# A change to a kernel

A Trainium2 kernel in raw Bass for eight cores. Each change is traced through the code before it is run; then its result is given, and at the end why.

## The inputs

From the reference program:

~~~python
D_MODEL = 2048
BATCH = 4
SEQ = 2048
DEPTH = 2
DEC_BATCH = 32
DEC_SEQ = 16
PAST_LEN = 1024
Q_BLOCK = 128
HEAD_DIM = 128
FOX_HEADS = 8
SB_HEADS = 8
FOX_WIDTH = FOX_HEADS * HEAD_DIM
SB_WIDTH = SB_HEADS * HEAD_DIM
N_AB = 4 * FOX_WIDTH + 4 * SB_WIDTH + FOX_HEADS
MLP_EXPAND = 2
C_WIDTH = MLP_EXPAND * D_MODEL
C_GROUPS = 16
C_GROUP_DIM = C_WIDTH // C_GROUPS
C_CHUNK = 128
RMS_EPS = 1e-6
LN_EPS = 1e-5
FORGET_BIAS = 2.0
ATTN_SCALE = HEAD_DIM ** -0.5
def setup_inputs(seed: int = 0) -> dict:
    key = jax.random.key(seed)
    ks = jax.random.split(key, 20)
    nrm = lambda k, shape, scale: jax.random.normal(k, shape, jnp.float32) * scale
    kv_shape = (DEC_BATCH, PAST_LEN, FOX_HEADS, HEAD_DIM)
    sb_shape = (DEC_BATCH, PAST_LEN, SB_HEADS, HEAD_DIM)
    return {
        'x_prompt': nrm(ks[0], (BATCH, SEQ, D_MODEL), 1.0),
        'x_sample': nrm(ks[1], (DEC_BATCH, DEC_SEQ, D_MODEL), 1.0),
        'cache_fox_k': nrm(ks[2], kv_shape, 1.0),
        'cache_fox_v': nrm(ks[3], kv_shape, 1.0),
        'cache_fox_logf': jax.nn.log_sigmoid(FORGET_BIAS + nrm(ks[4], (DEC_BATCH, PAST_LEN, FOX_HEADS), 1.0)),
        'cache_sb_k': nrm(ks[5], sb_shape, 1.0),
        'cache_sb_v': nrm(ks[6], sb_shape, 1.0),
        'norm0_g': 1.0 + nrm(ks[7], (D_MODEL,), 0.02),
        'w_in0': nrm(ks[8], (D_MODEL, N_AB), D_MODEL ** -0.5),
        'b_forget': FORGET_BIAS + nrm(ks[9], (FOX_HEADS,), 0.1),
        'w_out0': nrm(ks[10], (FOX_WIDTH + SB_WIDTH, D_MODEL), (FOX_WIDTH + SB_WIDTH) ** -0.5),
        'norm1_g': 1.0 + nrm(ks[11], (D_MODEL,), 0.02),
        'w_in1': nrm(ks[12], (D_MODEL, 3 * C_WIDTH), D_MODEL ** -0.5),
        'sgu_ln_g': 1.0 + nrm(ks[13], (C_WIDTH,), 0.02),
        'sgu_ln_b': nrm(ks[14], (C_WIDTH,), 0.02),
        'w_sp': nrm(ks[15], (C_GROUPS, C_CHUNK, C_CHUNK), C_CHUNK ** -0.5),
        'b_sp': 1.0 + nrm(ks[16], (C_GROUPS, C_CHUNK), 0.1),
        'w_out1': nrm(ks[17], (C_WIDTH, D_MODEL), C_WIDTH ** -0.5),
        'final_g': 1.0 + nrm(ks[18], (D_MODEL,), 0.02),
    }
~~~

## The kernel

This version passes the check below. Parts that the changes do not touch are left out, as marked.

~~~python
import numpy as np
from contextlib import ExitStack
import concourse.bass as bass
import concourse.mybir as mybir
from concourse.bass_utils import run_bass_kernel_spmd
F32 = mybir.dt.float32
BF16 = mybir.dt.bfloat16
F16 = mybir.dt.float16
AF = mybir.ActivationFunctionType
ALU = mybir.AluOpType
AX = mybir.AxisListType
D = 2048
# ... lines 13 to 17 left out
NTOK = 2112
NOWN = 1088
# ... lines 20 to 33 left out
NAT_OWN = tuple(range(8)) + (16,)
# ... lines 35 to 37 left out
PROJ += [("V", 0, i_) for i_ in range(17)] + [("Q", hh_, c_) for hh_ in range(2) for c_ in range(3)]
GATES = [("G", 0, 2), ("G", 1, 2), ("G", 0, 1), ("G", 0, 0), ("G", 1, 1), ("G", 1, 0)]
SLAB_OF = {"K": 0, "O": 0, "V": 1, "Q": 2, "G": 3}
def proj_cols(kind, i):
    if kind in "OV":
        return 256
    if kind in "QG":
        return QCH[i][1] - QCH[i][0]
    return 100 if kind == "X" else 512
def with_gates(tiles):
    total = sum(proj_cols(k, i) for k, a, i in tiles)
    out, done, gates = [], 0, list(GATES)
    for t in tiles:
        while gates and done >= 0.4 * total * (6 - len(gates)) / 6:
            out.append(gates.pop(0))
        out.append(t)
        done += proj_cols(t[0], t[2])
    return out + gates
GROUPS = [(1, 0), (1, 2), (1, 4), (1, 6), (0, 0), (0, 2), (0, 4), (0, 6)]
NSB = 4
SB_ORDER = [(512, pp) for pp in range(7, -1, -1)] + [(0, pp) for pp in range(3, -1, -1)]
FOX_ORDER = [(512, pp) for pp in range(8)] + [(0, pp) for pp in range(4)]
def steps_of(order):
    out = []
    for hh in range(2):
        for k, (base, pp) in enumerate(order):
            out.append(("p", hh, base, pp))
            if k % 6 == 5:
                out.append(("c", 2 * hh + k // 6, 0, 0))
    return out
STEPS = {1: steps_of(SB_ORDER), 0: steps_of(FOX_ORDER)}
NSTEP = 28
def step_lo(base, pp):
    return max(pp * 128, base) - base
def step_cols(st):
    return 512 - step_lo(st[2], st[3]) if st[0] == "p" else 256
TILE = []
PLAN = {}
STREAM_TILE = {}
def gate_chunks(base):
    return (1, 2) if base else (0, 1)
def new_tile(kind, g, a, i):
    TILE.append((kind, g, a, i))
    return ("tile", len(TILE) - 1)
PLAN[-1] = []
first_q_ = [("Q", hh_, c_) for hh_ in range(2) for c_ in range(3)]
for p_ in range(18):
    if p_ < 17:
        PLAN[-1].append(("N", p_))
# ... lines 87 to 89 left out
    if p_ in (5, 9):
        PLAN[-1].append(new_tile("X", 0, 0, (p_ - 5) // 4))
    PLAN[-1].append(new_tile("V", 0, 0, i_))
    if i_ in NAT_OWN:
        PLAN[-1].append(new_tile("O", 0, 0, i_))
    if i_ == 9:
        PLAN[-1].append(new_tile("X", 0, 0, 2))
    if 8 <= i_ <= 13:
        PLAN[-1].append(new_tile(*first_q_[i_ - 8][:1], 0, *first_q_[i_ - 8][1:]))
    if i_ in (13, 14):
        PLAN[-1].append(new_tile("K", 0, i_ - 13, 2))
PLAN[-1] += [("L", 0), new_tile("K", 0, 0, 3), new_tile("K", 0, 1, 3), ("L", 1)]
GATE_OF = {}
# ... lines 103 to 109 stand in the diff
    ev_ = []
    done_ = 0
    upto_ = 0
    for s_ in range(NSTEP + lag_):
        if s_ < NSTEP:
            ev_.append(("Z", s_))
        for part_ in range(2):
            upto_ += weight_[s_] / 2
            while todo_ and done_ < total_ * upto_ / sum(weight_):
                k_, a_, i_ = todo_.pop(0)
                ev_.append(new_tile(k_, g_ if k_ == "G" else g_ + 1, a_, i_))
                done_ += proj_cols(k_, i_)
                if k_ == "G":
                    GATE_OF[g_, a_, i_] = ev_[-1][1]
            if part_ == 0 and s_ + 2 < NSTEP and steps_[s_ + 2][0] == "c":
                for hh_ in range(2):
                    ev_.append(new_tile("T", g_, steps_[s_ + 2][1], hh_))
            if part_ == 0 and not m_ and s_ + 2 < NSTEP and steps_[s_ + 2][0] == "p" and steps_[s_ + 2][3] == 0:
                ev_.append(new_tile("F", g_, steps_[s_ + 2][1], steps_[s_ + 2][2]))
            if part_ == 0 and s_ == NSTEP - 1 and g_ < 7 and GROUPS[g_ + 1][0] == 0:
                ev_.append(new_tile("F", g_ + 1, 0, 512))
            if part_ == 0 and m_ and 1 <= s_ <= NSTEP:
                ev_.append(("C", s_ - 1))
            if part_ == 1 and s_ >= lag_:
                ev_.append(("V", s_ - lag_))
                k_, hh_, b_, pp_ = steps_[s_ - lag_]
                assert all((g_, h_, 2) in GATE_OF for h_ in range(2)) if k_ == "c" else (
# ... lines 137 to 142 stand in the diff
    kind, g, a, i = TILE[T]
# ... lines 144 to 150 stand in the diff
GROUP_END = {}
CACHE_TILE = {}
OUT_TILES = []
GATE_NO = {}
for T_, (k_, g_, a_, i_) in enumerate(TILE):
    if k_ == "X":
        GROUP_END[g_] = max(GROUP_END[g_], T_)
    if k_ in SLAB_OF:
        SLAB_END[4 * g_ + SLAB_OF[k_]] = T_
        if k_ != "G":
            GROUP_END[g_] = T_
    if k_ == "T":
        CACHE_TILE[4 * g_ + a_, i_] = T_
    if k_ == "O" or (k_ == "V" and i_ in NAT_OWN):
        OUT_TILES.append(T_)
    if k_ == "G":
        GATE_NO[T_] = len(GATE_NO)
PROMPT_NO = {}
# ... lines 169 to 171 left out
for g_ in range(8):
    base_g = g_ if g_ < NSB else g_ - NSB
    pn_ = 24 * base_g
    for s_, (k_, hh_, b_, pp_) in enumerate(STEPS[GROUPS[g_][0]]):
        if k_ == "p":
            PROMPT_NO[g_, s_] = pn_
            pn_ += 1
sum_, sum1_, last_ = 0, 0, None
for g_ in range(NSB):
    for s_, (k_, hh_, b_, pp_) in enumerate(STEPS[1]):
        if k_ != "p":
            continue
        PRIOR[g_, s_] = last_
        if pp_ > 0:
            sum_ += 1
            if pp_ < (7 if b_ else 3):
                sum1_ += 1
        SUM_NO[g_, s_] = sum_
        SUM1_NO[g_, s_] = sum1_
        last_ = NSTEP * g_ + s_
# ... lines 192 to 195 left out
SLAB_V1 = 32
assert all(SLAB_END[n_] < SLAB_END[n_ + 1] for n_ in range(31) if n_ % 4 != 3 and n_ > 2)
GATE_TILE = [T_ for T_ in range(len(TILE)) if TILE[T_][0] == "G"]
OUT_NO = {T_: n_ for n_, T_ in enumerate(OUT_TILES)}
STREAM_DONE = [T_ for T_ in range(len(TILE)) if TILE[T_][0] == "S"]
FROW_TILE = {(g_, a_, i_): T_ for T_, (k_, g_, a_, i_) in enumerate(TILE) if k_ == "F"}
# ... lines 202 to 207 stand in the diff
    def din(name, shape):
        return nc.dram_tensor(name, list(shape), F32, kind="ExternalInput").ap()
    def dout(name, shape):
        return nc.dram_tensor(name, list(shape), F32, kind="ExternalOutput").ap()
    xall = din("xall", [NTOK, D])
    ck = [din("cfk", [4096, 1024]), din("csk", [4096, 1024])]
# ... lines 214 to 240 left out
    with st:
        arena = st.enter_context(nc.sbuf_tensor("arena", [128, ARENA // 4], F32))
        banks = [st.enter_context(nc.psum_tensor(f"bank{i}", [128, 512], F32)) for i in range(8)]
        def sem(name):
            return st.enter_context(nc.semaphore(name))
# ... lines 246 to 258 left out
        class Region:
            def __init__(self, top, end=ARENA):
                self.top, self.end = top, end
            def take(self, shape, dt):
# ... lines 263 to 265 left out
                assert self.top <= self.end, (shape, self.top, self.end)
# ... lines 267 to 273 left out
        ones_b = cst_b[:, B_ONES, :]
# ... lines 275 to 290 left out
        mixT = main.take([128, 16, NOWN], BF16)
# ... lines 292 to 295 left out
        KT = [main.take([128, 2, NTOK], BF16) for _ in range(2)]
        mark0 = main.top
        rC = Region(mark0)
        Vg = [rC.take([128, 17, 256], BF16) for _ in range(2)]
# ... lines 300 to 307 left out
        rowg = rC.take([128, 32], F32)
        end_off = rC.top
        ubuf = [rC.take([128, 512], F32) for _ in range(2)]
        abuf = [[rC.take([128, 512], BF16) for _ in range(2)] for _ in range(2)]
        sums_off = rC.top
        spb = [[rC.take([128, 512], F16) for _ in range(2)] for _ in range(2)]
# ... lines 314 to 319 stand in the diff
            raw = Vg[1].rearrange("p a b -> p (a b)") if n == 1 else slab_raw[n % NSLAB]
            if n == 0:
                raw = mixT.rearrange("p a b -> p (a b)")[:, 6 * D:8 * D]
            return raw[:, 0:rows * ncols].rearrange("p (c n) -> p c n", c=rows)
        def wait_slab_used(pool, n):
            if n < SLAB_V1:
                pool.wait_ge(s_pt, SLAB_END[n] + 1)
# ... lines 327 to 339 left out
        def load_first_v(pool):
            src = w_in0.rearrange("(c p) n -> p c n", p=128)
            v = slab_view(1, 16, 264)
            m, h0 = GROUPS[0]
            c0 = m * 4096 + 2048 + h0 * 128
# ... lines 345 to 351 left out
        def load_group_slab(pool, n):
            g, j = divmod(n, 4)
            m, h0 = GROUPS[g]
            slab_load(pool, n, w_in0, m * 4096 + (1024, 2048, 0, 3072)[j] + h0 * 128, 256)
        s_v1 = sem("v1_tile_made")
        s_uz = sem("uz_chunk_made")
        s_pt = sem("proj_tile_made")
# ... lines 359 to 366 left out
        xt = [mixT.rearrange("p a b -> p (a b)")[:, 2 * D * k:2 * D * (k + 1)].bitcast(F32) for k in range(3)]
        xn = [KT[1].rearrange("p a b -> p (a b)")[:, k * D:(k + 1) * D] for k in range(2)]
# ... lines 369 to 440 left out
        def act_norm0(act, p):
            for k in ((0, 1) if p == 0 else (p + 1,)):
# ... lines 443 to 452 left out
                act.activation(out=r, in_=r, func=AF.Ln, scale=1.0 / D, bias=1e-6).then_inc(s_rstd, 1)
                act.wait_ge(s_rstd, 3 * k + 2)
                act.activation(out=r, in_=r, func=AF.Exp, scale=-0.5).then_inc(s_rstd, 1)
        def act_forget(act, part):
            if part == 0:
                act.wait_ge(s_lga, 17)
                for j, (r0, r1, t0, t1) in enumerate(LGP):
                    v = lg[r0:r1, t0:t1, :]
                    act.activation(out=v, in_=v, func=AF.Exp, scale=-1.0).then_inc(s_lge, 1)
                    act.wait_ge(s_lge, 2 * j + 1)
                    act.activation(out=v, in_=v, func=AF.Ln, bias=1.0).then_inc(s_lge, 1)
        def dve_norm0(dve, p):
# ... lines 465 to 468 left out
            for k in ((0, 1) if p == 0 else (p + 1,)):
# ... lines 470 to 473 left out
                dve.tensor_scalar(out=xn[k % 2][0:rows, :], in0=xt[k % 3][0:rows, :], scalar1=ssq[0:rows, k:k + 1],
                                  scalar2=None, op0=ALU.mult).then_inc(s_xn, 1)
# ... lines 476 to 479 left out
            for half in range(2):
                pv3 = bank_bf(3 + (p % 2) * 2 + half).rearrange("p (a b) -> p a b", a=8)
                dve.wait_ge(s_tp, 2 * p + half + 1)
                dve.tensor_tensor(out=hT[:, half * 8:(half + 1) * 8, t0:t0 + rows], in0=pv3[:, :, 0:rows],
                                  in1=gT[:, half * 8:(half + 1) * 8].unsqueeze(2).to_broadcast([128, 8, rows]),
                                  op=ALU.mult).then_inc(s_hT, 1)
        def dve_forget(dve, part):
            if part == 0:
                for j, (r0, r1, t0, t1) in enumerate(LGP):
                    dve.wait_ge(s_lge, 2 * j + 2)
                    dve.tensor_scalar(out=logf[r0:r1, t0:t1, :], in0=lg[r0:r1, t0:t1, :], scalar1=-1.0, scalar2=None,
                                      op0=ALU.mult).then_inc(s_lf, 1)
                dve.wait_ge(s_lf, 2)
                dve.tensor_tensor(out=pair, in0=logf[:, 0:8, :], in1=logf[:, 8:16, :], op=ALU.add).then_inc(s_sp0, 1)
                dve.memset(Spre[:, 0, :], 0.0).then_inc(s_sp0, 1)
                for pp in range(7):
                    dve.wait_ge(s_sp0, 2 + pp)
                    dve.tensor_tensor(out=Spre[:, pp + 1, :], in0=Spre[:, pp, :], in1=pair[:, pp, :],
                                      op=ALU.add).then_inc(s_sp0, 1)
                dve.memset(csuf[:, 7, :], 0.0).then_inc(s_csuf, 1)
                dve.wait_ge(s_clf, 64)
                for t in range(6, -1, -1):
                    dve.wait_ge(s_csuf, 7 - t)
                    dve.tensor_tensor(out=csuf[:, t, :], in0=csuf[:, t + 1, :], in1=clfT[:, t + 1, :], op=ALU.add).then_inc(s_csuf, 1)
# ... lines 504 to 507 left out
            dve.tensor_scalar(out=Fneg, in0=banks[7][:, 0:128].rearrange("p (a b) -> p a b", a=16), scalar1=-1.0,
                              scalar2=None, op0=ALU.mult).then_inc(s_F2, 1)
            dve.wait_ge(s_pG, 1)
            dve.tensor_copy(out=Gsuf, in_=banks[3][:, 0:256].rearrange("p (t n) -> p t n", t=8))
            dve.tensor_scalar(out=Gnew[0:64, :], in0=banks[3][0:64, 256:264], scalar1=-1.0, scalar2=None, op0=ALU.mult
# ... lines 513 to 553 left out
        s_ea = sem("tile_kept_act")
# ... lines 555 to 561 left out
        s_S = sem("sb_running_sum_made")
        s_S1 = sem("sb_running_sum_begun")
        s_c = sem("sb_suffix_summed")
        s_a = sem("sb_weights_made")
        s_v = sem("sb_values_added")
        s_so = sem("sb_out_gated")
        f_z = sem("fox_scores_made")
# ... lines 569 to 575 stand in the diff
        f_gs = sem("fox_stream_out_gated")
        def wait_bank(pe, T):
            if T >= 3:
                if DVE_EV[T - 3]:
                    pe.wait_ge(s_ed, DVE_EV[T - 3])
                if ACT_EV[T - 3]:
                    pe.wait_ge(s_ea, ACT_EV[T - 3])
        def pe_tile(pe, T):
            kind, g, hh, i = TILE[T]
            bk = banks[T % 3]
            wait_bank(pe, T)
            if kind == "T":
# ... lines 588 to 591 left out
                                       identity=ident_b)
                ins.then_inc(s_pt, 1)
                return
            if kind == "F":
                h = GROUPS[g][1] + hh
                for k in range(4):
# ... lines 598 to 603 stand in the diff
                for h in range(2):
                    for k in range(4 if i < 2 else 1):
                        rows, c0 = (128, (4 * h + k) * 128) if i < 2 else (64, h * 64)
                        ins = pe.transpose(out=bank_bf(T % 3)[:, c0:c0 + rows], in_=Knb[k][0:rows, h * 128:(h + 1) * 128],
                                           identity=ident_b[0:rows, 0:rows])
                ins.then_inc(s_pt, 1)
# ... lines 610 to 614 left out
            for c in range(16):
                slab_wait(pe, n, c)
                if kind in "KQG":
                    c0, c1 = KCH[i] if kind == "K" else QCH[i]
                    ins = pe.matmul(out=bk[:, 0:c1 - c0], lhsT=w[:, c, hh * 128:(hh + 1) * 128], rhs=hT[:, c, c0:c1],
                                    start=(c == 0), stop=(c == 15))
                else:
                    rows = tile_rows(i)
                    t0 = tok_col(i)
                    if g == 0 and c == 0:
                        pe.wait_ge(s_hT, 2 * NORM_POS[i] + 2)
                    ins = pe.matmul(out=bk[0:rows, 0:264 if n == 1 else 256], lhsT=hT[:, c, t0:t0 + rows],
                                    rhs=w[:, c, :], start=(c == 0), stop=(c == 15))
# ... lines 628 to 633 stand in the diff
            hg = GROUPS[g][0] * 8 + GROUPS[g][1]
            dve.wait_ge(s_pt, T + 1)
            if kind == "K":
                dve.tensor_copy(out=KT[g % 2][:, hh, i * 512:i * 512 + 512], in_=bk[:, :]).then_inc(s_ed, 1)
            elif kind == "V":
                rows = tile_rows(i)
                if g == 0:
                    dve.tensor_tensor(out=lg[0:rows, i, :], in0=bk[0:rows, 256:264], in1=bfB[0:rows, :], op=ALU.add
                                      ).then_inc(s_lga, 1)
                dve.tensor_copy(out=Vg[g % 2][0:rows, i, :], in_=bk[0:rows, 0:256]).then_inc(s_ed, 1)
            elif kind == "O":
                rows = tile_rows(i)
                dve.tensor_copy(out=Knb[i % 4][0:rows, :], in_=bk[0:rows, 0:256]).then_inc(s_ed, 1)
            elif kind == "X" and i < 2:
                dve.tensor_copy(out=KT[g % 2][:, :, i * 512:i * 512 + 512],
                                in_=bank_bf(T % 3).rearrange("p (h n) -> p h n", h=2)).then_inc(s_ed, 1)
            elif kind == "X":
                dve.tensor_copy(out=KT[g % 2][:, :, 2048:2112],
                                in_=bank_bf(T % 3)[:, 0:128].rearrange("p (h n) -> p h n", h=2)).then_inc(s_ed, 1)
            elif kind == "Q":
                c0, c1 = QCH[i]
                dve.tensor_scalar(out=QT[g % 2][:, hh, c0:c1], in0=bk[:, 0:c1 - c0], scalar1=SCALE, scalar2=None, op0=ALU.mult
                                  ).then_inc(s_ed, 1)
            elif kind == "G":
                c0, c1 = QCH[i]
                dve.wait_ge(s_gs, 3 * GATE_NO[T] + 3)
                dve.tensor_tensor(out=mixT[:, hg + hh, c0:c1], in0=bk[:, 0:c1 - c0], in1=gtmp[:, 0:c1 - c0], op=ALU.mult
                                  ).then_inc(s_ed, 1)
            elif kind == "F":
                k = fox_half(g, hh, i)
                if k == 1:
                    dve.wait_ge(s_S, SUM_TOTAL)
                    dve.wait_ge(s_c, 2 * NSTEP * NSB)
                elif k >= 2:
                    dve.wait_ge(f_t, 2 * FOX_END[k - 2] + 2)
                dve.tensor_copy(out=Frow[k % 2], in_=bk[:, :]).then_inc(s_ed, 1)
# ... lines 670 to 673 left out
        def wait_gates(dve, g, heads, chunks):
            dve.wait_ge(s_ed, max(DVE_EV[GATE_OF[g, hh, c]] for hh in heads for c in chunks))
        def act_tile(act, T):
            kind, g, hh, i = TILE[T]
            bk = banks[T % 3]
            if kind == "G":
                n = QCH[i][1] - QCH[i][0]
                k = 3 * GATE_NO[T]
                act.wait_ge(s_pt, T + 1)
                if k:
                    act.wait_ge(s_ed, DVE_EV[GATE_TILE[GATE_NO[T] - 1]])
                act.activation(out=gtmp[:, 0:n], in_=bk[:, 0:n], func=AF.Exp, scale=-1.0).then_inc(s_gs, 1)
                act.wait_ge(s_gs, k + 1)
# ... lines 687 to 692 stand in the diff
                    wait_stream_done(act, 4 * g + hh - 1)
                act.activation(out=KcT[:, 1, :], in_=bank_bf(T % 3), func=AF.Copy).then_inc(s_ea, 1)
            elif T in OUT_NO:
                n = OUT_NO[T]
                rows = tile_rows(i)
                act.wait_ge(s_pt, T + 1)
# ... lines 699 to 701 left out
                act.activation(out=stg[n % 3][0:rows, :], in_=bk[0:rows, 0:256], func=AF.Copy).then_inc(s_ea, 1)
        def sp_tile(sp, T):
            kind, g, hh, i = TILE[T]
            if T in OUT_NO:
                n = OUT_NO[T]
                rows = tile_rows(i)
                m, h0 = GROUPS[g]
                name = out_names[m][kind == "V"]
                dst = okv[name][i * 128:(i + 1) * 128, :] if i < 8 else okv[name + "_s"]
                sp.wait_ge(s_ea, ACT_EV[T])
                sp.dma_start(out=dst[:, h0 * 128:h0 * 128 + 256], in_=stg[n % 3][0:rows, :]).then_inc(s_stg[n % 3], 16)
        def wait_stream_done(eng, j):
            eng.wait_ge(s_pt, STREAM_DONE[j] + 1)
        def load_cache_k(pool, j):
            g, b = divmod(j, 4)
            m, h0 = GROUPS[g]
            if j:
                pool.wait_ge(s_pt, CACHE_TILE[j - 1, 1] + 1)
            pool.dma_start(out=Kc, in_=ck[m][b * 1024:(b + 1) * 1024, h0 * 128:h0 * 128 + 256].rearrange("(t p) n -> p t n", p=128)
                           ).then_inc(s_kc, 16)
        def load_cache_v(pool, j):
            g, b = divmod(j, 4)
            m, h0 = GROUPS[g]
            if j:
                wait_stream_done(pool, j - 1)
            pool.dma_start(out=Vc, in_=cv[m][b * 1024:(b + 1) * 1024, h0 * 128:h0 * 128 + 256].rearrange("(t p) n -> p t n", p=128)
                           ).then_inc(s_vc, 16)
        def pool_tile(pool, T):
            kind, g, hh, i = TILE[T]
# ... lines 731 to 750 left out
        def wait_values(eng, g, s):
            if STEPS[GROUPS[g][0]][s][0] == "c":
                eng.wait_ge(s_pt, STREAM_TILE[g, s] + 1)
            else:
                eng.wait_ge(s_v if g < NSB else f_v, PROMPT_NO[g, s] + 1)
        def pe_stream_values(pe, g, s, sums):
# ... lines 757 to 774 left out
            ins.then_inc(s_pt, 1)
        def pe_stream_scores(pe, g, b, o0, o1, masks, s_done):
            pe.wait_ge(s_ed, DVE_EV[CACHE_TILE[4 * g + b, 0]])
            pe.wait_ge(s_ea, ACT_EV[CACHE_TILE[4 * g + b, 1]])
# ... lines 779 to 795 left out
        def pe_scores_sb(pe, g, s):
# ... lines 797 to 809 left out
            lo = step_lo(base, pp)
            diag = pp * 128 >= base
            for z in range(2):
                kb = 8 * z + pp
# ... lines 814 to 819 left out
        def act_scores_sb(act, g, s):
# ... lines 821 to 823 left out
            lo, hi, nr = (step_lo(base, pp), 512, 128) if kind == "p" else (0, 256, 64)
# ... lines 825 to 829 left out
            for z, (rows, cs) in enumerate(parts):
# ... lines 831 to 833 left out
                act.activation(out=ubuf[z][0:rows, cs], in_=o[z][0:rows, cs], func=AF.Exp).then_inc(s_e, 1)
            if n >= 2:
                act.wait_ge(s_c, 2 * (n - 1))
                g2, s2 = divmod(n - 2, NSTEP)
                if (g2, s2) in SUM_NO and SUM_NO[g2, s2]:
                    act.wait_ge(s_S, SUM_NO[g2, s2])
            for z, (rows, cs) in enumerate(parts):
                act.wait_ge(s_e, 2 * n + z + 1)
                act.activation(out=spb[n % 2][z][0:rows, cs], in_=ubuf[z][0:rows, cs], func=AF.Ln, bias=1.0).then_inc(s_sp, 1)
        def pool_sum_sb(pool, g, s):
# ... lines 844 to 849 left out
            lo = step_lo(base, pp)
# ... lines 851 to 854 left out
            if SUM_NO[g, s] > 1:
                pool.wait_ge(s_S, SUM_NO[g, s] - 1)
            if k == 0:
                pool.tensor_tensor(out=new[:, lo:512], in0=spb[n % 2][0][:, lo:512], in1=spb[n % 2][1][:, lo:512], op=ALU.add
                                   ).then_inc(s_S, 1)
# ... lines 860 to 864 left out
            pool.tensor_tensor(out=new[:, lo1:512], in0=new[:, lo1:512], in1=Srun[k % 2][:, lo1:512], op=ALU.add
                               ).then_inc(s_S, 1)
        def pe_suffix_sb(pe, g, s):
# ... lines 868 to 881 left out
            lo = step_lo(base, pp)
# ... lines 883 to 885 left out
            if pp < first:
                lo1 = step_lo(base, pp + 1)
                pe.wait_ge(s_S, SUM_NO[divmod(PRIOR[g, s], NSTEP)])
# ... lines 889 to 893 left out
        def act_weights_sb(act, g, s):
# ... lines 895 to 897 left out
            lo = step_lo(base, pp) if kind == "p" else 0
            parts = ((128, slice(lo, 512)), (128, slice(lo, 512))) if kind == "p" else ((128, slice(0, 256)), (64, slice(0, 32)))
            if n >= 2:
                wait_values(act, *divmod(n - 2, NSTEP))
            for z, (rows, cs) in enumerate(parts):
                act.wait_ge(s_c, 2 * n + z + 1)
                act.activation(out=abuf[n % 2][z][0:rows, cs], in_=o[z][0:rows, cs], func=AF.Exp).then_inc(s_a, 1)
        def pe_values_sb(pe, g, s):
# ... lines 906 to 911 left out
            lo = step_lo(base, pp)
            half_no = 4 * g + 2 * hh + (base == 0)
            if pp == (7 if base else 3):
                if half_no:
                    pe.wait_ge(s_so, half_no)
            for z in range(2):
                kb = 8 * z + pp
# ... lines 919 to 923 left out
        def dve_values_sb(dve, g, s):
            kind, hh, base, pp = STEPS[1][s]
            hg = 8 + GROUPS[g][1]
            if kind == "c":
# ... lines 928 to 931 left out
                dve.wait_ge(s_pt, T + 1)
                dve.tensor_tensor(out=out, in0=banks[T % 3][:, 0:32].rearrange("p (h q) -> p h q", h=2), in1=out, op=ALU.mult
                                  ).then_inc(s_ed, 1)
            elif pp == 0:
                out = mixT[:, hg + hh, base:base + 512]
                wait_gates(dve, g, (hh,), gate_chunks(base))
                dve.wait_ge(s_v, PROMPT_NO[g, s] + 1)
                dve.tensor_tensor(out=out, in0=banks[7][:, :], in1=out, op=ALU.mult).then_inc(s_so, 1)
        def fox_banks(g, s):
            n = 2 * (NSTEP * (g - NSB) + s)
            return banks[3 + n % 3], banks[3 + (n + 1) % 3]
        def pe_scores_fox(pe, g, s):
            kind, hh, base, pp = STEPS[0][s]
            n = NSTEP * (g - NSB) + s
            o = fox_banks(g, s)
            if s == 0:
                pe.wait_ge(s_ed, DVE_EV[GROUP_END[g]])
                if g == NSB:
                    pe.wait_ge(s_a, 2 * NSTEP * NSB)
# ... lines 951 to 955 left out
            lo = step_lo(base, pp)
            diag = pp * 128 >= base
            for z in range(2):
                kb = 8 * z + pp
                if 2 * n + z >= 3:
                    pe.wait_ge(f_t, 2 * n + z - 2)
                ins = pe.matmul(out=o[z][:, lo:512], lhsT=KT[g % 2][:, hh, kb * 128:(kb + 1) * 128],
                                rhs=QT[g % 2][:, hh, base + lo:base + 512], start=True, stop=not diag)
                if diag:
                    ins = pe.matmul(out=o[z][:, lo:lo + 128], lhsT=ident_b, rhs=not_other_first(pp) if z else cst_b[:, B_NLE, :],
                                    start=False, stop=True)
                ins.then_inc(f_z, 1)
        def dve_scores_fox(dve, g, s):
            kind, hh, base, pp = STEPS[0][s]
            m, h0 = GROUPS[g]
            n = NSTEP * (g - NSB) + s
            o = fox_banks(g, s)
            if g == NSB and s == 0:
                dve.wait_ge(s_sp, 2 * NSTEP * NSB)
            for z in range(2):
                dve.wait_ge(f_z, 2 * n + z + 1)
                if n:
                    dve.wait_ge(f_p, 2 * (n - 1) + z + 1)
                if kind == "p":
                    lo = step_lo(base, pp)
                    if pp == 0 and z == 0:
                        dve.wait_ge(s_ed, DVE_EV[FROW_TILE[g, hh, base]])
                    dve.tensor_tensor(out=ubuf[z][:, lo:512], in0=o[z][:, lo:512],
                                      in1=Frow[fox_half(g, hh, base) % 2][:, lo:512], op=ALU.subtract).then_inc(f_t, 1)
                elif z == 0:
                    b = hh
                    dve.tensor_tensor(out=ubuf[0][:, 0:256].rearrange("p (t h q) -> p t h q", t=8, h=2),
                                      in0=o[0][:, 0:256].rearrange("p (t h q) -> p t h q", t=8, h=2),
                                      in1=Gsuf[:, :, b * 8 + h0:b * 8 + h0 + 2].unsqueeze(3).to_broadcast([128, 8, 2, 16]), op=ALU.add
                                      ).then_inc(f_t, 1)
                else:
                    dve.tensor_tensor(out=ubuf[1][0:64, 0:32].rearrange("p (h q) -> p h q", h=2),
                                      in0=o[1][0:64, 0:32].rearrange("p (h q) -> p h q", h=2),
                                      in1=Gnew[0:64, h0:h0 + 2].unsqueeze(2).to_broadcast([64, 2, 16]), op=ALU.add
                                      ).then_inc(f_t, 1)
        def act_scores_fox(act, g, s):
            kind, hh, base, pp = STEPS[0][s]
# ... lines 998 to 1004 stand in the diff
                    lo = step_lo(base, pp)
                    kb = 8 * z + pp
                    act.activation(out=abuf[s % 2][z][:, lo:512], in_=ubuf[z][:, lo:512], func=AF.Exp,
                                   bias=Fneg[:, kb, h0 + hh:h0 + hh + 1], scale=1.0).then_inc(f_p, 1)
                else:
                    rows, nc_ = (64, 32) if z else (128, 256)
                    act.activation(out=abuf[s % 2][z][0:rows, 0:nc_], in_=ubuf[z][0:rows, 0:nc_], func=AF.Exp).then_inc(f_p, 1)
        def fox_half(g, hh, base):
            return 4 * (g - NSB) + 2 * hh + (base == 0)
        def pe_values_fox(pe, g, s):
            kind, hh, base, pp = STEPS[0][s]
            n = NSTEP * (g - NSB) + s
            if kind == "c":
                pe.wait_ge(f_p, 2 * n + 2)
                pe_stream_values(pe, g, s, True)
# ... lines 1020 to 1039 stand in the diff
                T = STREAM_TILE[g, s]
                j = 4 * (g - NSB) + TILE[T][2]
                act.wait_ge(s_pt, T + 1)
                if j:
                    act.wait_ge(s_ed, DVE_EV[STREAM_DONE[4 * NSB + j - 1]])
# ... lines 1045 to 1060 stand in the diff
            if kind == "c":
                T = STREAM_TILE[g, s]
                b = TILE[T][2]
                j = 4 * (g - NSB) + b
                wait_gates(dve, g, (0, 1), (2,))
                dve.wait_ge(s_pt, T + 1)
                dve.wait_ge(f_rs, 2 * j + 2)
                if j:
                    dve.wait_ge(f_gs, j)
                dve.tensor_tensor(out=rowg, in0=banks[T % 3][:, 0:32], in1=rowf, op=ALU.mult).then_inc(s_ed, 1)
# ... lines 1071 to 1086 stand in the diff
                if what == "tile":
                    pe_tile(pe, x)
                elif what == "N":
                    pe_norm0(pe, x)
                elif what == "L":
                    pe_forget(pe, x)
                elif what == "Z" and sb:
                    pe_scores_sb(pe, g, x)
                elif what == "Z":
                    pe_scores_fox(pe, g, x)
                elif what == "C":
# ... lines 1098 to 1102 left out
        def act_window(act, g):
            sb = g >= 0 and g < NSB
            for what, x in PLAN[g]:
                if what == "tile":
                    act_tile(act, x)
                elif what == "N":
                    act_norm0(act, x)
                elif what == "L":
                    act_forget(act, x)
# ... lines 1112 to 1122 stand in the diff
                if what == "tile":
                    dve_tile(dve, x)
                elif what == "N":
                    dve_norm0(dve, x)
                elif what == "L":
                    dve_forget(dve, x)
                elif what == "Z" and not sb:
                    dve_scores_fox(dve, g, x)
                elif what == "V" and sb:
                    dve_values_sb(dve, g, x)
                elif what == "V":
                    dve_values_fox(dve, g, x)
        def pool_window(pool, g):
            for what, x in PLAN[g]:
                if what == "tile":
# ... lines 1138 to 1145 stand in the diff
            for what, x in PLAN[g]:
                if what == "tile":
                    sp_tile(sp, x)
                elif what == "N":
                    sp_norm0(sp, x)
                elif what == "L":
# ... lines 1152 to 1158 left out
        hpb += [KT[k].rearrange("p a b -> p (a b)").bitcast(F32)[:, 0:D] for k in range(2)]
# ... lines 1160 to 1170 left out
        OUT0_NO = {iq: t for t, iq in enumerate(OUT0_SEQ)}
# ... lines 1172 to 1176 left out
        def load_w_out0(pool, a, j):
            pool.wait_ge(s_pt, SLAB_END[31 if a else 29] + 1)
# ... lines 1179 to 1235 left out
        def act_out0(act):
            for i in range(9):
# ... lines 1238 to 1245 left out
                act.activation(out=r, in_=r, func=AF.Ln, scale=1.0 / D, bias=1e-6).then_inc(s_rstd1, 1)
                act.wait_ge(s_rstd1, 3 * i + 2)
                act.activation(out=r, in_=r, func=AF.Exp, scale=-0.5).then_inc(s_rstd1, 1)
        def dve_out0(dve):
            def normalise(i):
                rows = own_rows(i)
                dve.wait_ge(s_rstd1, 3 * i + 3)
                dve.tensor_scalar(out=xn5[i % 2][0:rows, :], in0=hpb[HP_BUF[i]][0:rows, :], scalar1=ssq5[0:rows, i:i + 1],
                                  scalar2=None, op0=ALU.mult).then_inc(s_xn1, 1)
            def keep(i):
                rows = own_rows(i)
                for half_ in range(2):
                    pv3 = bank_bf((i % 2) * 2 + half_).rearrange("p (a b) -> p a b", a=8)
                    dve.wait_ge(s_tp1, 2 * i + half_ + 1)
                    dve.tensor_tensor(out=h1T[:, half_ * 8:(half_ + 1) * 8, i * 128:i * 128 + rows], in0=pv3[:, :, 0:rows],
                                      in1=gT[:, 16 + half_ * 8:16 + (half_ + 1) * 8].unsqueeze(2).to_broadcast([128, 8, rows]),
                                      op=ALU.mult).then_inc(s_h1, 1)
# ... lines 1263 to 1285 left out
        s1, s2, rstd1, nmr1 = (rS.take([128, 9], F32) for _ in range(4))
# ... lines 1287 to 1375 left out
        def pool_layer1(pool):
# ... lines 1377 to 1380 left out
            for i in range(9):
                rows = own_rows(i)
                pool.wait_ge(s_nm, i + 1)
                pool.tensor_scalar(out=vb[0:rows, LN_DVE:32, i, :], in0=vb[0:rows, LN_DVE:32, i, :], scalar1=rstd1[0:rows, i:i + 1],
                                   scalar2=nmr1[0:rows, i:i + 1], op0=ALU.mult, op1=ALU.add).then_inc(s_vp, 1)
            for n in range(2, 4):
                load_uz(pool, n)
            for c in range(32):
                pool.wait_ge(s_up, 3 * (c + 1))
                pool.wait_ge(s_zs, 3 * (c + 1))
                pool.tensor_tensor(out=gT_view(c), in0=tprod, in1=szb, op=ALU.mult).then_inc(s_gt, 1)
# ... lines 1392 to 1398 left out
        def pe_v1_tile(pe, k, i):
# ... lines 1400 to 1403 left out
            bk = banks[V1_BANKS[t % 6]]
# ... lines 1405 to 1478 left out
        def act_layer1(act):
            def rstd_of(i):
# ... lines 1481 to 1483 left out
                act.activation(out=r, in_=s2[0:rows, i:i + 1], func=AF.Ln, bias=1e-5).then_inc(s_la, 1)
                act.wait_ge(s_la, 2 * i + 1)
                act.activation(out=r, in_=r, func=AF.Exp, scale=-0.5).then_inc(s_la, 1)
            act.wait_ge(s_hs[2], 16)
            act.wait_ge(s_hs[3], 16)
            for t, (k, i) in enumerate(V1_SEQ):
                sv = 15 - k
                rows = own_rows(i)
                bk = banks[V1_BANKS[t % 6]]
# ... lines 1493 to 1502 left out
            for c in range(32):
# ... lines 1504 to 1506 left out
                for bk, (t0, t1) in zip((2, 3, 7), QCH):
                    act.activation(out=szb[:, t0:t1], in_=banks[bk][:, 0:t1 - t0], func=AF.Silu).then_inc(s_zs, 1)
        def dve_layer1(dve):
# ... lines 1510 to 1514 left out
            def moments(i):
# ... lines 1516 to 1521 left out
                dve.tensor_scalar(out=m, in0=m, scalar1=1.0 / 4096, scalar2=None, op0=ALU.mult).then_inc(s_ln, 1)
                dve.wait_ge(s_ln, 5 * i + 3)
                dve.tensor_tensor(out=n, in0=m, in1=m, op=ALU.mult).then_inc(s_ln, 1)
                dve.wait_ge(s_ln, 5 * i + 4)
                dve.scalar_tensor_tensor(out=q, in0=q, scalar=1.0 / 4096, in1=n, op0=ALU.mult, op1=ALU.subtract).then_inc(s_ln, 1)
            def apply(i):
# ... lines 1528 to 1533 left out
                dve.tensor_scalar(out=vb[0:rows, 0:LN_DVE, i, :], in0=vb[0:rows, 0:LN_DVE, i, :], scalar1=r, scalar2=n, op0=ALU.mult,
                                  op1=ALU.add).then_inc(s_vn, 1)
            wait_hp_stored(dve)
            for k in range(14):
# ... lines 1538 to 1541 left out
                elif k == 3:
                    for hf in range(2):
                        dve.wait_ge(s_wt, hf + 1)
                        dve.tensor_tensor(out=WspT[:, hf * 8:(hf + 1) * 8, :], in0=bank_bf(hf).rearrange("p (g t) -> p g t", g=8),
                                          in1=MLE_b.unsqueeze(1).to_broadcast([128, 8, 128]), op=ALU.mult).then_inc(s_wk, 1)
# ... lines 1547 to 1572 left out
            for c in range(32):
# ... lines 1574 to 1576 left out
                dve.scalar_tensor_tensor(out=bias2, in0=RSW[:, g, :], scalar=betT[:, c:c + 1], in1=bspB[:, g, :], op0=ALU.mult,
                                         op1=ALU.add).then_inc(s_b2, 1)
# ... lines 1579 to 1597 left out
                if c < 8:
                    cs = slice(c * 512, (c + 1) * 512)
                    dve.tensor_scalar(out=vsf[0:64, cs], in0=vsf[0:64, cs], scalar1=rstd1[0:64, 8:9], scalar2=nmr1[0:64, 8:9],
                                      op0=ALU.mult, op1=ALU.add).then_inc(s_vg, 1)
                    dve.wait_ge(s_vg, 3 * c + 1)
                    dve.wait_ge(s_gb, 32 * (c + 1))
                    dve.tensor_tensor(out=vsf[0:64, cs], in0=vsf[0:64, cs], in1=gb[:, 0:512], op=ALU.mult).then_inc(s_vg, 1)
                    dve.wait_ge(s_vg, 3 * c + 2)
                    dve.tensor_tensor(out=vsf[0:64, cs], in0=vsf[0:64, cs], in1=gb[:, 512:1024], op=ALU.add).then_inc(s_vg, 1)
# ... lines 1607 to 1680 left out
        def dve_out1(dve):
# ... lines 1682 to 1685 left out
            def scale(i):
                rows = own_rows(i)
                dve.wait_ge(s_l7, 2 * i + 2)
                dve.scalar_tensor_tensor(out=hpF[i][0:rows, :], in0=hpF[i][0:rows, :], scalar=tot7[0:rows, i:i + 1],
                                         in1=gfB[0:rows, :], op0=ALU.mult, op1=ALU.mult).then_inc(s_y, 1)
            for j in range(6):
                c0, n = out1_cols(j)
                for i in range(9):
# ... lines 1694 to 1700 left out
                    dve.tensor_tensor(out=hpF[i][0:rows, c0:c0 + n], in0=banks[OUT1_BANKS[t % 8]][0:rows, 0:n],
                                      in1=hpF[i][0:rows, c0:c0 + n], op=ALU.add).then_inc(s_a7, 1)
# ... lines 1703 to 1722 left out
        def act_rstd2(act, i):
# ... lines 1724 to 1726 left out
            act.activation(out=r, in_=r, func=AF.Ln, scale=1.0 / D, bias=1e-6).then_inc(s_l7, 1)
            act.wait_ge(s_l7, 2 * i + 1)
            act.activation(out=r, in_=r, func=AF.Exp, scale=-0.5).then_inc(s_l7, 1)
# ... lines 1730 to 1792 left out
def kernel(x_prompt, x_sample, cache_fox_k, cache_fox_v, cache_fox_logf, cache_sb_k, cache_sb_v,
# ... lines 1794 to 1821 left out
    R = res.results
# ... lines 1823 to 1845 left out
~~~

## The check

Each version is built for the chip and then run in the instruction-level simulator with its race detector on. The run must end, and the outputs must be finite and agree with the reference within bounds. A version can fail by a data race, a semaphore race, a deadlock, NaN or inf, wrong values, a read of memory that it has not written, or a refusal by the build. The simulator fills memory that was never written with NaN and refuses most reads of bytes that still belong to an earlier tile. The race detector takes semaphore waits and drains, with what follows from them, as order. Queue order serves between TensorE's matmuls and transposes, except in the row-tile case below; on another engine it does not order a compute instruction's write after an earlier compute instruction's read, whatever the distance. It also counts as data races, when nothing orders them, two engines on one PSUM bank and 32-partition quadrant, reads included; two matmuls from different row tiles of one tiling mode into one bank and quadrant; and two Pool instructions in which different Q7 cores both read or both write the same 16 partitions, the cores being counted from each operand's start partition. A wait on an engine's compute instruction covers its earlier compute instructions. Most reads of SBUF or PSUM bytes last written under another tensor's name are refused, padding included.

## Change 1, to the kernel above

~~~diff
--- before.py
+++ after.py
@@ -103,7 +103,7 @@
 for g_ in range(8):
     m_ = GROUPS[g_][0]
     steps_ = STEPS[m_]
-    lag_ = 2 if m_ else 1
+    lag_ = 2
     weight_ = [step_cols(st_) + 256 for st_ in steps_] + [256] * lag_
     todo_ = with_gates(PROJ if g_ < 7 else [])
     total_ = sum(proj_cols(t_[0], t_[2]) for t_ in todo_) * (1 if g_ < 7 else 2.5)
@@ -137,6 +137,9 @@
                     pp_ != (0 if m_ else 7 if b_ else 3) or all((g_, hh_, c_) in GATE_OF for c_ in gate_chunks(b_)))
                 if steps_[s_ - lag_][0] == "c":
                     STREAM_TILE[g_, s_ - lag_] = new_tile("S", g_, steps_[s_ - lag_][1], 0)[1]
+                k_, hh_, b_, pp_ = steps_[s_ - lag_ - 1] if s_ > lag_ else ("c", 0, 0, 0)
+                if not m_ and k_ == "p" and pp_ == (7 if b_ else 3):
+                    ev_.append(new_tile("R", g_, hh_, b_))
     assert not todo_
     PLAN[g_] = ev_
 def on_dve(T):
@@ -144,7 +147,7 @@
     return kind in "KVQGSFXO" or (kind == "T" and i == 0)
 def on_act(T):
     kind, g, a, i = TILE[T]
-    return kind == "O" or (kind == "V" and i in NAT_OWN) or (kind == "T" and i == 1)
+    return kind in "OR" or (kind == "V" and i in NAT_OWN) or (kind == "T" and i == 1)
 DVE_EV = np.cumsum([on_dve(T) for T in range(len(TILE))]).tolist()
 ACT_EV = np.cumsum([on_act(T) for T in range(len(TILE))]).tolist()
 SLAB_END = {}
@@ -202,6 +205,19 @@
 SUM_TOTAL = sum_
 FOX_END = {4 * (g_ - NSB) + 2 * hh_ + (b_ == 0): NSTEP * (g_ - NSB) + s_ for g_ in range(NSB, 8)
            for s_, (k_, hh_, b_, pp_) in enumerate(STEPS[0]) if k_ == "p" and pp_ == (7 if b_ else 3)}
+FOX_ADDED = {}
+FOX_SUMMED = []
+ROW_TILE = []
+f_ = 0
+for g_ in range(NSB, 8):
+    for s_, (k_, hh_, b_, pp_) in enumerate(STEPS[0]):
+        if k_ == "p":
+            f_ += 2 if pp_ else 1
+        FOX_ADDED[g_, s_] = f_
+        if k_ == "p" and pp_ == (7 if b_ else 3):
+            f_ += 2
+            FOX_SUMMED.append(f_)
+            ROW_TILE += [T_ for T_, t_ in enumerate(TILE) if t_ == ("R", g_, hh_, b_)]
 KEY_TILE = {(g_, i_): T_ for T_, (k_, g_, a_, i_) in enumerate(TILE) if k_ == "O"}
 def build_program():
     nc = bass.Bass("TRN2", target_bir_lowering=False)
@@ -314,6 +330,10 @@
         Srun = [rC.take([128, 512], F16) for _ in range(2)]
         recip = view_at(sums_off, [128, 512], F32)
         quot = view_at(sums_off + 2048, [128, 512], F32)
+        wsum = {g: (mixT[:, 6:8, :] if g < 7 else KT[0]).rearrange("p a b -> p (a b)")[:, 0:2048] for g in range(NSB, 8)}
+        wsum_f = {g: wsum[g][:, 0:1024].bitcast(F32) for g in wsum}
+        wsum_hi = {g: wsum[g][:, 1024:1536] for g in wsum}
+        wsum_lo = {g: wsum[g][:, 1536:2048] for g in wsum}
         Frow = [rC.take([128, 512], F32), view_at(sums_off + 4096, [128, 512], F32)]
         s_slab = [[sem(f"slab{i}_{q}_landed") for q in range(4)] for i in range(NSLAB)]
         def slab_view(n, rows, ncols):
@@ -569,7 +589,8 @@
         f_t = sem("fox_exponents_made")
         f_p = sem("fox_weights_made")
         f_v = sem("fox_values_added")
-        f_r = sem("fox_sums_act_steps")
+        f_s = sem("fox_row_sum_steps")
+        f_r = sem("fox_sums_inverted")
         f_o = sem("fox_out_divided")
         f_g = sem("fox_out_gated")
         f_rs = sem("fox_stream_sums_act_steps")
@@ -598,6 +619,11 @@
                     ins = pe.matmul(out=bk[:, k * 128:(k + 1) * 128],
                                     lhsT=Fneg[:, i // 128 + k, h:h + 1].to_broadcast([128, 128]), rhs=ident_f, start=True, stop=True)
                 ins.then_inc(s_pt, 1)
+                return
+            if kind == "R":
+                pe.wait_ge(f_s, FOX_SUMMED[fox_half(g, hh, i)])
+                pe.matmul(out=bk[:, :], lhsT=ones_b, rhs=wsum_hi[g], start=True, stop=False)
+                pe.matmul(out=bk[:, :], lhsT=ones_b, rhs=wsum_lo[g], start=False, stop=True).then_inc(s_pt, 1)
                 return
             if kind == "X":
                 pe.wait_ge(s_ed, DVE_EV[KEY_TILE[g, (3, 7, 16)[i]]])
@@ -628,6 +654,16 @@
             ins.then_inc(s_pt, 1)
         def dve_tile(dve, T):
             kind, g, hh, i = TILE[T]
+            if kind == "R":
+                k = fox_half(g, hh, i)
+                dve.wait_ge(f_r, k + 1)
+                if k:
+                    dve.wait_ge(f_g, k)
+                dve.tensor_tensor(out=quot, in0=banks[6 + k % 2][:, :], in1=recip, op=ALU.mult).then_inc(f_o, 1)
+                out = mixT[:, GROUPS[g][1] + hh, i:i + 512]
+                wait_gates(dve, g, (hh,), gate_chunks(i))
+                dve.wait_ge(f_o, k + 1)
+                dve.tensor_tensor(out=out, in0=quot, in1=out, op=ALU.mult).then_inc(f_g, 1)
             if not on_dve(T):
                 return
             bk = banks[T % 3]
@@ -687,6 +723,16 @@
                 act.activation(out=gtmp[:, 0:n], in_=gtmp[:, 0:n], func=AF.Ln, bias=1.0).then_inc(s_gs, 1)
                 act.wait_ge(s_gs, k + 2)
                 act.activation(out=gtmp[:, 0:n], in_=gtmp[:, 0:n], func=AF.Exp, scale=-1.0).then_inc(s_gs, 1)
+            elif kind == "R":
+                k = fox_half(g, hh, i)
+                act.wait_ge(s_pt, T + 1)
+                if k:
+                    act.wait_ge(f_o, k)
+                else:
+                    act.wait_ge(s_S, SUM_TOTAL)
+                act.activation(out=recip, in_=bk[:, :], func=AF.Ln).then_inc(s_ea, 1)
+                act.wait_ge(s_ea, ACT_EV[T])
+                act.activation(out=recip, in_=recip, func=AF.Exp, scale=-1.0).then_inc(f_r, 1)
             elif kind == "T" and i == 1:
                 act.wait_ge(s_pt, T + 1)
                 if 4 * g + hh:
@@ -998,7 +1044,10 @@
             m, h0 = GROUPS[g]
             n = NSTEP * (g - NSB) + s
             if NSTEP * g + s >= 2:
-                wait_values(act, *divmod(NSTEP * g + s - 2, NSTEP))
+                g2, s2 = divmod(NSTEP * g + s - 2, NSTEP)
+                wait_values(act, g2, s2)
+                if g2 >= NSB:
+                    act.wait_ge(f_s, FOX_ADDED[g2, s2])
             for z in range(2):
                 act.wait_ge(f_t, 2 * n + z + 1)
                 if kind == "p":
@@ -1020,20 +1069,44 @@
                 return
             lo = step_lo(base, pp)
             half_no = fox_half(g, hh, base)
-            if pp == 0:
-                if half_no:
-                    pe.wait_ge(f_o, half_no)
-                else:
-                    pe.wait_ge(s_so, 4 * NSB)
+            if pp == 0 and half_no == 1:
+                pe.wait_ge(s_so, 4 * NSB)
+            elif pp == 0 and half_no:
+                pe.wait_ge(f_o, half_no - 1)
             end = pp == (7 if base else 3)
             for z in range(2):
                 kb = 8 * z + pp
                 pe.wait_ge(f_p, 2 * n + z + 1)
-                pe.matmul(out=banks[7][:, lo:512], lhsT=Vg[g % 2][:, kb, hh * 128:(hh + 1) * 128], rhs=abuf[s % 2][z][:, lo:512],
-                          start=(pp == 0 and z == 0), stop=(end and z == 1))
-                ins = pe.matmul(out=banks[6][:, lo:512], lhsT=ones_b, rhs=abuf[s % 2][z][:, lo:512],
-                                start=(pp == 0 and z == 0), stop=(end and z == 1))
+                ins = pe.matmul(out=banks[6 + half_no % 2][:, lo:512], lhsT=Vg[g % 2][:, kb, hh * 128:(hh + 1) * 128],
+                                rhs=abuf[s % 2][z][:, lo:512], start=(pp == 0 and z == 0), stop=(end and z == 1))
             ins.then_inc(f_v, 1)
+        def pool_sum_fox(pool, g, s):
+            kind, hh, base, pp = STEPS[0][s]
+            if kind == "c":
+                return
+            n = NSTEP * (g - NSB) + s
+            lo = step_lo(base, pp)
+            acc = wsum_f[g]
+            p0, p1 = abuf[s % 2]
+            upto = FOX_ADDED[g, s]
+            pool.wait_ge(f_p, 2 * n + 2)
+            if pp == 0:
+                if upto > 1:
+                    pool.wait_ge(f_s, upto - 1)
+                pool.tensor_tensor(out=acc, in0=p0, in1=p1, op=ALU.add).then_inc(f_s, 1)
+            else:
+                pool.wait_ge(f_s, upto - 2)
+                pool.tensor_tensor(out=acc[:, lo:512], in0=acc[:, lo:512], in1=p0[:, lo:512], op=ALU.add).then_inc(f_s, 1)
+                pool.wait_ge(f_s, upto - 1)
+                pool.tensor_tensor(out=acc[:, lo:512], in0=acc[:, lo:512], in1=p1[:, lo:512], op=ALU.add).then_inc(f_s, 1)
+            if pp == (7 if base else 3):
+                k = fox_half(g, hh, base)
+                if k:
+                    pool.wait_ge(s_pt, ROW_TILE[k - 1] + 1)
+                pool.wait_ge(f_s, upto)
+                pool.tensor_copy(out=wsum_hi[g], in_=acc).then_inc(f_s, 1)
+                pool.wait_ge(f_s, upto + 1)
+                pool.tensor_tensor(out=wsum_lo[g], in0=acc, in1=wsum_hi[g], op=ALU.subtract).then_inc(f_s, 1)
         def act_values_fox(act, g, s):
             kind, hh, base, pp = STEPS[0][s]
             if kind == "c":
@@ -1045,16 +1118,6 @@
                 act.activation(out=rowf, in_=banks[T % 3][:, 64:96], func=AF.Ln).then_inc(f_rs, 1)
                 act.wait_ge(f_rs, 2 * j + 1)
                 act.activation(out=rowf, in_=rowf, func=AF.Exp, scale=-1.0).then_inc(f_rs, 1)
-            elif pp == (7 if base else 3):
-                k = fox_half(g, hh, base)
-                act.wait_ge(f_v, PROMPT_NO[g, s] + 1)
-                if k:
-                    act.wait_ge(f_o, k)
-                else:
-                    act.wait_ge(s_S, SUM_TOTAL)
-                act.activation(out=recip, in_=banks[6][:, :], func=AF.Ln).then_inc(f_r, 1)
-                act.wait_ge(f_r, 2 * k + 1)
-                act.activation(out=recip, in_=recip, func=AF.Exp, scale=-1.0).then_inc(f_r, 1)
         def dve_values_fox(dve, g, s):
             kind, hh, base, pp = STEPS[0][s]
             m, h0 = GROUPS[g]
@@ -1071,16 +1134,6 @@
                 out = mixT[:, h0:h0 + 2, 1024 + 16 * b:1040 + 16 * b]
                 dve.wait_ge(s_ed, DVE_EV[T])
                 dve.tensor_tensor(out=out, in0=rowg.rearrange("p (h q) -> p h q", h=2), in1=out, op=ALU.mult).then_inc(f_gs, 1)
-            elif pp == (7 if base else 3):
-                k = fox_half(g, hh, base)
-                dve.wait_ge(f_r, 2 * k + 2)
-                if k:
-                    dve.wait_ge(f_g, k)
-                dve.tensor_tensor(out=quot, in0=banks[7][:, :], in1=recip, op=ALU.mult).then_inc(f_o, 1)
-                out = mixT[:, h0 + hh, base:base + 512]
-                wait_gates(dve, g, (hh,), gate_chunks(base))
-                dve.wait_ge(f_o, k + 1)
-                dve.tensor_tensor(out=out, in0=quot, in1=out, op=ALU.mult).then_inc(f_g, 1)
         def pe_window(pe, g):
             sb = g >= 0 and g < NSB
             for what, x in PLAN[g]:
@@ -1112,11 +1165,14 @@
                 elif what == "Z" and sb:
                     act_scores_sb(act, g, x)
                 elif what == "Z":
-                    act_scores_fox(act, g, x)
+                    if x < 2:
+                        act_scores_fox(act, g, x)
                 elif what == "C":
                     act_weights_sb(act, g, x)
                 elif not sb:
                     act_values_fox(act, g, x)
+                    if x + 2 < NSTEP:
+                        act_scores_fox(act, g, x + 2)
         def dve_window(dve, g):
             sb = g >= 0 and g < NSB
             for what, x in PLAN[g]:
@@ -1138,8 +1194,10 @@
                     pool_tile(pool, x)
                 elif what == "N":
                     pool_norm0(pool, x)
-                elif what == "Z" and g < NSB:
+                elif what == "Z" and 0 <= g < NSB:
                     pool_sum_sb(pool, g, x)
+                elif what == "Z":
+                    pool_sum_fox(pool, g, x)
                 elif what == "V" and STEPS[GROUPS[g][0]][x][0] == "c":
                     pool_stream(pool, 4 * g + STEPS[GROUPS[g][0]][x][1])
         def sp_window(sp, g):
~~~

### Trace

1. Hunks in order.
- Planner: `lag_` becomes 2 for fox groups, and an "R" tile is placed one iteration after the V event of a half's last step.
- `on_act`: gains "R", which shifts `ACT_EV`.
- New tables: `FOX_ADDED`, `FOX_SUMMED`, `ROW_TILE`.
- Buffers: `wsum*` over `mixT[:, 6:8, :]` (g 4..6) or `KT[0]` (g 7).
- Semaphores: `f_s` is new, and `f_r` now counts once per half.
- `pe_tile` R: two matmuls into `banks[T % 3]`. `dve_tile` R: the quotient from bank 6 or 7. `act_tile` R: Ln and Exp into `recip`.
- `act_scores_fox`: an extra `f_s` wait.
- `pe_values_fox`: the sums matmul goes, and the output bank is `6 + half_no % 2`.
- `pool_sum_fox` is new. The old ends of `act_values_fox` and `dve_values_fox` are removed.
- Windows: ACT issues scores x+2 after V(x); Pool sums at Z.

2. Placement of R. A fox group has 14 steps per head: six p, a c, six p, a c. With `FOX_ORDER`, the ends (512,7) and (0,3) fall at steps 8, 12, 22, 26. R is appended when `s_ - 3` is an end, so at `s_` = 11, 15, 25, 29. The loop runs to 28+2-1 = 29, so the last R exists. At 15 and 29 V(13) and V(27) also create S tiles. `new_tile("S")` runs before R and the V event precedes R in `ev_`, so tile numbers and PE order agree.

3. Counts of `f_s`. Half 0 gives 1 + 7*2 = 15, then +2, so `FOX_SUMMED[0]` = 17. Half 1 gives 1 + 6 + 2, so 26. Step 9 has `upto` = 18 and waits 17, the completed lo of half 0. Step 10 has `upto` = 20, waits 18, adds, waits 19, adds. At step 12 `upto` = 24; the copy waits 24 and the subtract waits 25. Only Pool increments `f_s`, each instruction behind a wait on the one before it, so no wait can be met by different increments. `ROW_TILE` is appended in the order of `fox_half`: 512 first, then 0. Every Pool operand starts at partition 0.

4. Are the accumulated columns written? At pp 0, `step_lo` is 0 for both bases and the first add writes all 512 columns of `acc`. ACT writes `abuf[s % 2][z][:, lo:512]` for both z, and Pool reads exactly `lo:512`. Pool touches SBUF only. The adds are bf16 into fp32, and hi plus lo carries the fp32 sum to the PE with small loss.

5. Can ACT overwrite `abuf` under Pool? Scores s wait on values of s-2 and `FOX_ADDED[g2, s2]`, which counts both adds of s-2 but not the hi/lo pair, and those do not read `abuf`. A c step adds nothing and Pool returns. This closes on `act.wait_ge(f_s, FOX_ADDED[g2, s2])`.

6. `wsum` over `mixT` rows 6 and 7: 2*1088 = 2176 bf16 cover the 2048 used. Row 6 starts 13056 bytes in, a multiple of 4. Does anything write rows 6 and 7 in windows 4 to 6? Fox rows are `h0 + hh` with h0 = 0, 2, 4 there; SB rows start at 8. Gates of group 7 are created with `g_ if k_ == "G"`, so in window 7. The last R of window 6 is an earlier PE instruction than any of those gate tiles, and DVE waits `s_pt` at T+1, which covers it. The norm buffers in `mixT` were finished with in window -1.

7. `wsum` over `KT[0]` in window 7. Group 7 reads `KT[1]`. The first Pool write waits `f_p` of step 0, which follows `f_t`, then `f_z` of group 7, after every PE read of `KT[0]` by group 6. No K tile of a group 8 exists. Afterwards `hpb += [KT[k]...` loads residual rows there. The waits on that load are left out, so its order against the last `wsum` reads cannot be settled; it stays a risk.

8. Banks 6 and 7. Half 0 now waits on nothing for its bank at its first values matmul. Is bank 6 free of SB use? PE has waited `s_a` at `2 * NSTEP * NSB` at the first fox scores, which covers ACT's reads of every suffix bank. SB values use bank 7, read by DVE under `s_so`; half 1 waits `s_so` 16. Half k from 2 on waits `f_o` at k-1, the read of half k-2 from the same bank. For half 2, V(14) at `s_` = 16 follows R of half 0 at 11. The quotient of half k reads one bank while the next half fills the other. Its order behind the values comes through R: ACT waits `s_pt`, DVE then waits `f_r`, and PE order puts the values before R.

9. R's own bank. `wait_bank` covers tile T-3 with either count. ACT's Ln increments `s_ea` to `ACT_EV[T]`; plan order equals tile order, so tile T+3 waits for that read. The Exp waits `s_ea` before reading `recip`. Reuse of `recip` waits `f_o` at k. First use waits `SUM_TOTAL`, and `s_pt` stands behind all SB suffix reads of `spb`. `quot` reuse waits `f_g` at k. PE takes hi with `start=True`, lo with `start=False`. The Trainium skill's PSUM page says the first matmul clears the written bits over its bank and the next then adds, which is the wanted sum.

10. Deadlock between Pool and ACT? At Z(s) Pool waits `f_p` of step s, which ACT makes after V(s-2), in the same iteration. ACT first needs values and sums of s-2, done earlier on PE and Pool, and `f_t` of s, which DVE makes at Z(s) after `f_p` of s-1. That came one iteration earlier. Steps 0 and 1 are issued at their own Z events and steps 2 to 27 once each after V(0) to V(25).

11. Row waits: Pool at 12, 22, 26 and the next group's 8 needs R from 11, 15, 25, 29, each earlier. PE's R at 11 needs Pool's step 8. Cache tiles for c step 13 come at iteration 11 while `pool_stream` of the previous c runs at V(6), iteration 8, so the longer lag leaves room. Slab loads issued by `pool_tile` are left out; Pool trails by at most one iteration, whereas a slab lasts several.

12. Removed blocks. The waits `f_v` and `f_r` at 2k+2 went with their users; no printed line still uses the old `f_r` count. `f_o` and `f_g` still advance once per half, to 16. In `pool_window` "Z" occurs only for g >= 0, so the else branch meets fox groups only. The final R adds an ACT read of a bank in 0 to 2 near out0; the out0 waits are left out, but `f_g` at 16 would cover it.

13. Weighing. No printed line yields a fault. The riskiest new access is `wsum` in `KT[0]` during window 7: its start is closed by `pool.wait_ge(f_p, 2 * n + 2)`, its end rests on the unseen load waits of `hpb`. Next is bank 6 without a wait for half 0, closed by `pe.wait_ge(s_a, 2 * NSTEP * NSB)`. The forecast is a pass, with a data race at the `KT[0]` handover as the main alternative.

Verdict before the run: it passes the check (chance of passing: 73 in 100).

### Result

The version passed the check. It also gave the right result on a Trainium2 chip.

## Why change 1 passed

A near version deadlocked:

~~~text
DeadlockException: Deadlock detected!
simulate(): machine quiescent with 5 timeline(s) still parked — deadlock:
  Core 0: ACT waits for PE, PE waits for ACT.
  Core 0: ACT is stuck at I-25364 (EventSemaphore, just before kernel.py:1056): proj_tile_made (Sem114) is 302 and must be >= 303. PE I-8639 (Matmult, kernel.py:820) would add 1, but comes 28 instructions after I-8611, where PE is stuck; 185 more instructions would add to it.
[cut]
~~~

From that version to this one:

~~~diff
--- before.py
+++ after.py
@@ -1166,9 +1166,12 @@
                     act_scores_sb(act, g, x)
                 elif what == "Z":
-                    act_scores_fox(act, g, x)
+                    if x < 2:
+                        act_scores_fox(act, g, x)
                 elif what == "C":
                     act_weights_sb(act, g, x)
                 elif not sb:
                     act_values_fox(act, g, x)
+                    if x + 2 < NSTEP:
+                        act_scores_fox(act, g, x + 2)
         def dve_window(dve, g):
             sb = g >= 0 and g < NSB
~~~

The change makes PE's R tile wait for Pool's row sums, and a later PE tile in turn waits for ACT. It also raises `lag_` to 2 for fox groups, and the easy break is ACT's program order under that lag.

In the near version ACT ran `act_scores_fox(act, g, x)` at the Z event. For x >= 2 that call begins with `wait_values(act, g2, s2)` for step x-2. When x-2 is a "c" step, this is `eng.wait_ge(s_pt, STREAM_TILE[g, s] + 1)`. With `lag_` = 2 the planner puts V(x-2) near the end of iteration x, after Z(x) and after that iteration's tiles other than S and R. ACT therefore parked before its share of the tiles that PE had to get past first. The message shows this: ACT needs `proj_tile_made` 303 and has 302, while PE is stuck 28 instructions before the Matmult that would add 1. The message says that PE waits for ACT; the count is not in the part shown, and is likely `s_ea` in a bank wait, or another count that ACT makes in the same iteration.

The passing lines issue scores x+2 only after `act_values_fox(act, g, x)`, so ACT has already handled every tile planned before V(x), and PE can reach the stream tile. Only `if x < 2` stays at Z, where the wait, if any, concerns the preceding group. The rule comes from the code: a queue must not wait on an event before it has issued the work that the other queue needs from it to reach that event.

The trace in hindsight. The forecast was right. Step 10 decided it: it placed ACT's scores of step s "after V(s-2), in the same iteration", which is the order the near version lacked, though it did not name the cycle through the stream tile and PE's wait for ACT. Step 12's "would cover it" and step 7's handover of `KT[0]` rested on left-out lines; the pass in the simulator and the right result on the chip settle that no fault showed there. The counts of 17, 26 and 24 for `f_s`, the R iterations 11, 15, 25, 29 and V(0) to V(25) all recount.

To carry over. When a lag between two queues grows, check for each wait moved with it that the waiting queue has first issued everything the signalling queue needs before it reaches that signal, here ACT's tiles before the stream tile's `s_pt`.
